# A change to a kernel

A Trainium2 kernel in raw Bass. Each change is traced through the code before it is run; then its result is given, and at the end why.

## The inputs

From the reference program:

~~~python
D_MODEL = 1024
BATCH = 1
SEQ = 512
DEPTH = 2
CHUNK = 64
Q_BLOCK = 128
HEAD_DIM = 64
HEADS_FOX = 6
HEADS_SB = 5
HEADS_DSA = 5
IDX_HEADS = 8
IDX_DIM = 64
DSA_TOPK_MAX = 256
D_FF = 4 * D_MODEL
PLE_DIM = 256
ROPE_THETA = 10000.0
LN_EPS = 1e-5
N_BRANCH = 3
NEG = -1e30
DEEPNORM_ALPHA = (2 * DEPTH) ** 0.25
DEEPNORM_BETA = (8 * DEPTH) ** -0.25
W_FOX = HEADS_FOX * HEAD_DIM
W_SB = HEADS_SB * HEAD_DIM
W_DSA = HEADS_DSA * HEAD_DIM
IN_SPLITS = (W_FOX, W_FOX, W_FOX, HEADS_FOX,
             W_SB, W_SB, W_SB,
             W_DSA, HEAD_DIM, HEAD_DIM,
             IDX_HEADS * IDX_DIM, IDX_DIM, IDX_HEADS,
             N_BRANCH * D_MODEL)
C_IN = sum(IN_SPLITS)
D_NSA = 512
D_LRU = 512
D_CONV = 512
D_MIX = D_NSA + D_LRU + D_CONV
N_HEADS = D_NSA // HEAD_DIM
N_KV = 2
N_REP = N_HEADS // N_KV
KV_W = N_KV * HEAD_DIM
L_CMP = 32
S_CMP = 16
CMP_HIDDEN = 256
L_SLC = 64
K_SEL = 16
WINDOW = 512
LRU_BLOCKS = 8
LRU_BLOCK_W = D_LRU // LRU_BLOCKS
LRU_CONV = 4
def setup_inputs(seed=0):
    out = dict(first_inputs(seed))
    for name, value in second_inputs(seed + 1).items():
        if name != "x":
            out[name + "_2"] = value
    return out
def setup_inputs(seed=0):
    import zlib
    import numpy as np
    out = dict(_drawn_inputs(seed))
    spreads = {}
    factors = {'b_forget': 2.748,
     'norm_g_2': 3.154,
     'b_gate_2': 22.011,
     'cmp_pos_2': 8.0,
     'lru_b_a_2': 25.983,
     'lru_b_i_2': 8.0,
     'conv_dw_b_2': 5.063,
     'conv_ln_g_2': 8.0,
     'conv_ln_b_2': 8.0,
     'final_g_2': 8.051,
     'lru_conv_b_2': 2.795}
    for name, (base, spread) in spreads.items():
        noise = np.random.default_rng([zlib.crc32(name.encode()), seed]).standard_normal(out[name].shape)
        drawn = base * np.exp(spread * noise) if base else spread * noise
        out[name] = __import__('jax').numpy.asarray(drawn.astype(out[name].dtype))
    for name, factor in factors.items():
        out[name] = (out[name] * factor).astype(out[name].dtype)
    return out
~~~

## The kernel

This version passes the check below. Parts that the changes do not touch are left out, as marked.

~~~python
from contextlib import ExitStack
import math
import numpy as np
import concourse.bass as bass
from concourse import mybir
F32 = mybir.dt.float32
F32R = mybir.dt.float32r
BF16 = mybir.dt.bfloat16
I32 = mybir.dt.int32
ALU = mybir.AluOpType
ACT = mybir.ActivationFunctionType
AX = mybir.AxisListType.X
P = 128
SEQ = 512
# ... lines 15 to 17 left out
HD = 64
SLOTS = 4
DEPTH = 2
NEG = -1e30
MARK = -3e38
ALPHA = (2 * DEPTH) ** 0.25
# ... lines 24 to 27 left out
A_IKF, A_S4D4Q, A_S4KDK, A_DKIK, A_DQ, A_IQ = 16, 17, 18, 19, 20, 22
A_NPROJ = 26
A_GATE = A_NPROJ
A_UP = A_GATE + 3 * KT
A_OUT = A_UP + KT
A_PLE = A_OUT + KT
A_FFN = A_PLE + 2
A_PG = A_FFN + 64
A_UNITS = A_PG + KT
assert A_UNITS % SLOTS == 0
A_GROUPS = A_UNITS // SLOTS
A_VT = (0, 1, 2, 3, 4, 5, A_IKF)
# ... lines 40 to 46 stand in the diff
STK_FILL = ((13, 3), (16, 2), (18, 2))
DSA_FILL = ((20, 2), (22, 1), (23, 1))
V_FOX, V_SB, V_S4, V_DSA, V_IW = 0, 384, 640, 704, 6 * P + 72
C_ID, C_ROT, C_TRI, C_CAUS, C_STRICT, C_ST01, C_CHUNK = (P * n for n in range(7))
C_QA = 7 * P
C_QB = C_QA + 6
C_KA = C_QB + 6
C_KB = C_KA + 1
C_N = C_KB + 1
PA_G1, PA_B1, PA_G2, PA_B2, PA_BF, PA_N = 0, 8, 16, 24, 32, 33
B_GA, B_GB = (0, 2, 4, 6), (1, 3, 5, 7)
# ... lines 58 to 62 left out
B_OUTL, B_OUTC, B_OUTN = 48, 52, 56
# ... lines 64 to 66 left out
CONV_K, LRU_K = 31, 4
UC_W, UP_W = CONV_K - 1 + SEQ, LRU_K - 1 + SEQ
NBLK = 31
NB2 = 2 * NBLK
RMS_EPS = 1e-6
PB_G, PB_BG, PB_BA, PB_BI, PB_LAM, PB_LCW, PB_LCB = 0, 8, 9, 13, 17, 21, 37
PB_DW, PB_DWB, PB_LNG, PB_LNB, PB_POS, PB_N = 41, 165, 169, 173, 177, 209
B_BANKED = tuple(u for u in range(B_UNITS) if not (B_CMPV <= u < B_CMPV + 4 or B_BD <= u < B_CMPK + 4 or u in (B_CMP2, B_CMP2 + 1)))
PB_FINAL, PB_INV = DEPTH * PB_N, DEPTH * PB_N + KT
class Plan:
    pass
def plan(nc, ctx):
    S = Plan()
    S.nc = nc
# ... lines 81 to 85 left out
    S.raw = [at(f"w_raw{s}", [P, W], F32, 4 * s) for s in range(SLOTS)]
    S.wh = [at(f"w_hi{s}", [P, W], F32R, 16 + 4 * s) for s in range(SLOTS)]
    S.wl = [at(f"w_lo{s}", [P, W], F32R, 32 + 4 * s) for s in range(SLOTS)]
    S.xh = at("x_hi", [P, KT * SEQ], F32R, 48)
    S.xl = at("x_lo", [P, KT * SEQ], F32R, 64)
    S.gates = at("gates", [P, 3 * KT * SEQ], F32, 80)
    S.ml = at("merged_lo", [P, KT * SEQ], F32R, 80)
    S.plep = at("ple_proj", [P, KT * SEQ], F32, 80)
    S.qkv = at("proj", [P, A_NPROJ * SEQ], F32, 96)
    S.t = at("ln_in", [P, KT * SEQ], F32, 96)
    S.yacc = at("ffn_sum", [P, KT * SEQ], F32, 96)
    S.praw = at("p_raw", [P, 2 * SEQ], F32, 112)
    S.ph = at("p_hi", [P, 2 * SEQ], F32R, 116)
    S.pl = at("p_lo", [P, 2 * SEQ], F32R, 120)
    S.r = [at(f"idx_relu{e}", [P, SEQ], F32, 96 + 2 * e) for e in range(2)]
    S.sacc = at("idx_sum", [P, 9 * P], F32, 100)
    S.nz = [at(f"neg_abs{e}", [P, n], F32, kb) for e, n, kb in ((0, 3 * P, WK + 16.5), (1, SEQ, 128))]
    S.score = at("idx_score", [P, 9 * P], F32, 140)
    S.dmask = at("sparse_mask", [P, 9 * P], BF16, 144.5)
    S.rh = at("rhs_hi", [P, KT * SEQ], F32R, 130)
    S.rl = at("rhs_lo", [P, KT * SEQ], F32R, 146)
    S.vt = at("v_tok", [P, QB * A_NVT * P], F32, 148)
    S.otok = at("o_tok", [P, QB * D], F32, 162)
    S.mh = at("merged_hi", [P, KT * SEQ], F32R, 162)
    S.cos = at("cos", [P, SEQ], F32, 178)
    S.sin = at("sin", [P, SEQ], F32, 180)
    S.con = at("constants", [P, C_N], F32, 182)
    S.ones = at("ones", [P, P], F32, 185.75)
    S.negones = at("neg_ones", [P, P], F32, 186.25)
    S.idb = at("ident_bf", [P, P], BF16, 186.75)
    S.causb = at("causal_bf", [P, P], BF16, 187)
    S.strictb = at("strict_bf", [P, P], BF16, 187.25)
    S.chunkb = at("chunk_bf", [P, P], BF16, 187.5)
    S.wk = [at(f"work{n}", [P, SEQ], F32, WK + 2 * n) for n in range(8)]
    S.sp = at("softplus_sum", [P, 11 * P], F32, WK + 6)
    S.stk_w = at("stick_weights", [P, 10 * P], F32, WK + 11.5)
    S.c = at("log_f_sum", [P, SEQ], F32, WK + 16)
# ... lines 123 to 126 left out
    S.prmA = small("params_a", DEPTH * PA_N)
    S.cur = small("params_cur", PA_N)
    S.nm = [small(f"neg_max{e}", 1) for e in range(4)]
    S.top = [small(f"top8_{b}", 8) for b in range(3)]
    S.tick = small("tick", 32)
    S.eps = small("ln_eps", 1)
    S.res = at("residual", [P, KT * SEQ], F32, 80)
    S.q = at("b_q", [P, 4 * SEQ], F32, 96)
    S.kv = {n: at(f"b_{n}", [P, SEQ], F32, 104 + 2 * i) for i, n in enumerate(("kc", "ks", "kw", "vc", "vs", "vw", "gl"))}
    S.vbd = at("cmp_values", [P, 2 * 4 * HD], F32, 110)
    S.vtok = {"s": at("b_vs_tok", [P, SEQ], F32, 174.75), "w": at("b_vw_tok", [P, SEQ], F32, 112)}
    S.gate = at("b_gate_tok", [P, QB * 3 * B_HEADS], F32, 116)
    S.cm = at("cmp_norm", [P, 2 * QB * B_HEADS], F32, 116.5)
    S.mnh, S.mnl = at("nsa_hi", [P, 4 * SEQ], F32R, 142), at("nsa_lo", [P, 4 * SEQ], F32R, 118)
    S.zl, S.zc, S.zn = (at(f"silu_z_{n}", [P, 4 * SEQ], F32, 118 + 8 * i) for i, n in enumerate(("lru", "conv", "nsa")))
    S.uc = at("glu_out", [P, 4 * UC_W], F32, 142)
    S.cpt = at("cmp_turned", [P, 2 * SEQ], F32, 150.5)
    S.cacc = at("conv_sum", [P, 4 * SEQ], F32, 150.5)
    S.up = at("lru_in", [P, 4 * UP_W], F32, 158.5)
    S.la = at("lru_log_a", [P, 4 * SEQ], F32, 158.5)
    S.xc = at("lru_conv", [P, 4 * SEQ], F32, 166.75)
    S.xch, S.xcl = at("lru_conv_hi", [P, 4 * SEQ], F32R, 142), at("lru_conv_lo", [P, 4 * SEQ], F32R, 158.5)
    S.hkh, S.hkl = (at(f"cmp_hid_k_{n}", [P, 2 * NB2], F32R, 176.75 + d) for n, d in (("hi", 0), ("lo", 0.5)))
    S.kcb = at("cmp_keys", [P, HD], F32, 177.75)
    S.blk = [at(f"cmp_blocks_{n}", [P, 16 * NB2], F32, WK + kb) for kb, n in ((4, "k"), (0, "v"))]
    S.blkl = [at(f"cmp_blocks_{n}_lo", [P, 16 * NB2], F32R, WK + kb) for kb, n in ((4, "k"), (0, "v"))]
    S.blkh = [at(f"cmp_blocks_{n}_hi", [P, 16 * NB2], F32R, kb) for kb, n in ((122, "k"), (118, "v"))]
    S.lri, S.lrt = at("lru_i", [P, 4 * SEQ], F32, 142), at("lru_tmp", [P, 4 * SEQ], F32, 166.75)
    S.lnsq = [S.kv["vc"], S.kv["vw"], S.kv["kc"], S.wk[1]]
    S.lnstd = S.kv["vw"]
    S.unh, S.unl = at("un_hi", [P, 4 * SEQ], F32R, WK + 8), at("un_lo", [P, 4 * SEQ], F32R, 150.5)
    S.hvh, S.hvl = at("cmp_hid_v_hi", [P, SEQ], F32R, WK + 2), at("cmp_hid_v_lo", [P, SEQ], F32R, 104)
    S.pos = at("positions", [P, SEQ], I32, 166.75)
    S.tab = [at(f"angle{n}", [P, SEQ], F32, 118 + 2 * n) for n in range(4)]
    S.prmB = at("params_b", [P, SEQ], F32, WK + 16)
    S.cmask = small("cmp_mask", QB * 32)
    S.curB = small("params_b_cur", PB_N)
    S.lam = [small(f"lam{n}", 4) for n in range(5)]
    S.rg2, S.rs2 = small("gate_inv", 2), small("row_sums", 4)
    S.eps2, S.halfpi, S.tiny = small("rms_eps", 1), small("half_pi", 1), small("tiny", 1)
    S.ps = [nc.alloc_psum_tensor(f"bank{n}", [P, SEQ], F32) for n in range(8)]
    S.X = S.ps[4:]
    S.cmx, S.csum = ([S.X[3][:, 256 + 32 * n + 16 * h:256 + 32 * n + 16 * h + 16] for h in range(2)] for n in range(2))
    def sem(name):
        return ctx.enter_context(nc.semaphore(name))
    def ring(name):
        return [sem(f"{name}{s}") for s in range(SLOTS)]
    S.raw_landed, S.hi_ready, S.lo_ready = ring("raw_landed"), ring("hi_ready"), ring("lo_ready")
    S.unit_done, S.bank_free = ring("unit_done"), ring("bank_free")
    S.sem = sem
    S.con_landed = sem("con_landed")
# ... lines 178 to 184 stand in the diff
    S.logf_in = sem("logf_in")
    S.logf_out = sem("logf_out")
    S.idx_ready = sem("idx_ready")
    S.relu_done = sem("relu_done")
    S.idx_acc = sem("idx_acc")
    S.mask_ready = sem("mask_ready")
    S.fox_staged = sem("fox_staged")
    S.fox_aug = sem("fox_aug")
    S.stk_z = sem("stk_z")
    S.stk_na = sem("stk_na")
    S.stk_ln = sem("stk_ln")
    S.stk_sp = sem("stk_sp")
    S.stk_c = sem("stk_c")
    S.stk_a = sem("stk_a")
    S.stk_o = sem("stk_o")
    S.stk_oev = sem("stk_oev")
    S.ot_ready = sem("ot_ready")
    S.ot_hi = sem("ot_hi")
    S.ot_done = sem("ot_done")
    S.merge_x = sem("merge_x")
    S.merge_done = sem("merge_done")
    S.t_ready = sem("t_ready")
    S.ln_mean = sem("ln_mean")
    S.ln_off, S.ln_offsq, S.ln_v = sem("ln_off"), sem("ln_offsq"), sem("ln_v")
    S.ple_in, S.ple_out = sem("ple_in"), sem("ple_out")
    S.ln_d = sem("ln_d")
    S.norm_sq = sem("norm_sq")
    S.norm_var = sem("norm_var")
    S.norm_std = sem("norm_std")
    S.norm_y = sem("norm_y")
    S.norm_hi = sem("norm_hi")
    S.ffn_act = sem("ffn_act")
    S.ffn_h = sem("ffn_h")
    S.p_landed = sem("p_landed")
    S.p_ready = sem("p_ready")
    S.y_ready = sem("y_ready")
    S.out_done = sem("out_done")
    S.pb_landed = sem("pb_landed")
# ... lines 223 to 286 left out
def cols(t, j, n=SEQ, w=None):
    w = n if w is None else w
    return t[:, j * n:j * n + w] if isinstance(j, int) else t[:, bass.ds(j * n, w)]
def pe_unit(S, pe, u, g, out, rh, rl, ready=None, n0=0, bank=None):
    s = u % SLOTS
    pe.wait_ge(S.lo_ready[s], g + 1)
    pe.wait_ge(S.bank_free[s], g + 1 if bank is None else bank)
# ... lines 294 to 297 left out
    return S.last
def pe_side_by_side(S, pe, us, g, rh, rl, ready, n0, banks=None, free=None):
    for k in range(KT):
        pe.wait_ge(ready, n0 + k + 1)
        for u in us:
            s = u % SLOTS
            if k == 0:
                pe.wait_ge(S.lo_ready[s], g + 1)
                pe.wait_ge(S.bank_free[s], banks[s] if banks else g + 1)
# ... lines 307 to 309 left out
            if k == KT - 1:
                S.last.then_inc(S.unit_done[s], 1)
# ... lines 312 to 315 left out
            free(u % SLOTS)
        pe_unit(S, pe, u, g, S.ps[u % SLOTS][:, :], rh, rl,
                bank=banks[u % SLOTS] if banks else None).then_inc(S.unit_done[u % SLOTS], 1)
def pe_tile(S, s, w, out, rh, rl, k, first, last, lo=0, hi=P):
    nc = S.nc
    wh, wl = (t[s][lo:hi, w * P:(w + 1) * P] for t in (S.wh, S.wl))
    xh, xl = (t[lo:hi, k * SEQ:(k + 1) * SEQ] if isinstance(k, int) else t[lo:hi, bass.ds(k * SEQ, SEQ)] for t in (rh, rl))
    nc.tensor.matmul(out, wh, xh, start=first, stop=False)
    nc.tensor.matmul(out, wh, xl, start=False, stop=False)
    S.last = nc.tensor.matmul(out, wl, xh, start=False, stop=last)
def act_split(S, act, u, g):
# ... lines 327 to 338 stand in the diff
def pool_program(S, pool):
    nc = S.nc
    def splits(n, first):
        with pool.Fori(0, n) as g:
            for s in range(SLOTS):
                pool_split(S, pool, s, first + g)
    splits(DEPTH * A_GROUPS, 0)
    for L in range(DEPTH):
        first = B_BD // SLOTS
        splits(first, GB(L, 0))
        for s in range(2):
# ... lines 350 to 355 left out
        last = B_OUTL // SLOTS
        splits(last - first - 1, GB(L, B_BD + SLOTS))
# ... lines 358 to 368 left out
        splits(B_GROUPS - last - 1, GB(L, B_OUTC))
    for s in range(SLOTS):
        pool_split(S, pool, s, DEPTH * (A_GROUPS + B_GROUPS))
class Pair:
    def __init__(self, S, n, b, key, mask, value, bank, heads=(0, 1), gate=None, first=None, begins=True, ends=True, depth=2):
# ... lines 374 to 380 left out
        self.first = first
# ... lines 382 to 385 left out
def half(e):
    return slice(64 * e, 64 * e + 64)
def count_before(pairs, n, e=0):
    return sum(len(h.heads) for h in pairs[:n]) + sum(x < e for x in pairs[n].heads)
def pairs_pe(S, pe, Z, h0, p0, pairs, ident, fill, ready, depth=2):
# ... lines 391 to 412 left out
    def values(n):
# ... lines 414 to 417 left out
        terms = [h.first] if h.first else []
# ... lines 419 to 428 left out
    for n in range(N):
        staged = n + 1 < N and any(True for _ in ready(n + 1, "scores"))
# ... lines 431 to 466 left out
def pairs_dve(S, dve, Z, h0, p0, pairs, after):
# ... lines 468 to 473 left out
    def scale(n):
        h = pairs[n]
        lo, hi = h.heads[0], h.heads[-1] + 1
        r = S.rg2[:, lo:hi]
        dve.wait_ge(Z.p, h0 + count_before(pairs, n) + len(h.heads))
        nc.vector.reciprocal(r, S.rs2[:, 2 * h.par + lo:2 * h.par + hi])
# ... lines 480 to 501 left out
def vt_head(S, k, col, head):
    c = k * A_NVT * P + col + head * HD
    return S.vt[:, c:c + HD]
def tile_rows(S, u, half):
    return S.qkv[64 * half:64 * half + 64, u * SEQ:(u + 1) * SEQ]
# ... lines 507 to 519 left out
def nsa_pairs(S):
    pairs = []
    for n in range(4 * QB * 2):
# ... lines 523 to 525 left out
        def compressed(e, t=t, b=b):
            c = (2 * b + e) * P
            return S.vbd[:, (4 * e + t) * HD:(4 * e + t + 1) * HD], S.cpt[:, c:c + P]
        gate = S.gate[:, :].rearrange("p (b e t c) -> p b e t c", b=QB, e=2, t=B_REP)[:, b, :, t, 1 + br]
        pairs.append(Pair(S, n, b, lambda e, t=t, b=b, w=w, k=k: (S.q[half(e), t * SEQ + b * P:t * SEQ + w], k[half(e), 0:w]),
                          (S.causb[:, :], b * P), lambda e, x, v=v: v[:, x * P + e * HD:x * P + (e + 1) * HD],
                          (S.ps[3], S.X[3])[t % 2], gate=gate, first=None if br else compressed, begins=not br, ends=br == 1))
    return pairs
def cols2(t, c0, i, stride, w):
    return t[:, c0 + i * stride:c0 + i * stride + w] if isinstance(i, int) else t[:, bass.ds(i * stride + c0, w)]
# ... lines 536 to 543 left out
def stk_pe(S, pe, n0, h0, heads, fill=None):
# ... lines 545 to 564 left out
    for m in range(N):
# ... lines 566 to 576 left out
        nc.tensor.matmul(bank[:, 0:w], S.con[:, C_TRI:C_TRI + P], S.sp[:, sp_col(i, e):sp_col(i, e) + w], start=False,
                         stop=False, skip_group_check=True)
        for j in range(i + 1, QB):
            wj = SEQ - j * P
            nc.tensor.matmul(bank[:, w - wj:w], S.negones[:, :], S.sp[:, sp_col(j, e):sp_col(j, e) + wj], start=False,
# ... lines 582 to 604 left out
def stk_dve(S, dve, n0, h0, outs, between=None):
# ... lines 606 to 611 left out
    def step(m):
# ... lines 613 to 615 left out
        return e, n, S.nz[m % 2][:, 0:w], S.sp[:, sp_col(i, e):sp_col(i, e) + w], stk_bank(S, m)[:, 0:w]
    def parts(m):
        e, n, t, sp, z = step(m)
# ... lines 619 to 621 left out
        nc.vector.tensor_scalar(sp, z, 0.0, None, ALU.max)
        dve.drain()
        nc.vector.scalar_tensor_tensor(out=t, in0=sp, scalar=-2.0, in1=z, op0=ALU.mult, op1=ALU.add).then_inc(S.stk_na, 1)
    def softplus(m):
        _, _, t, sp, _ = step(m)
        dve.wait_ge(S.stk_ln, n0 + m + 1)
        nc.vector.tensor_tensor(sp, sp, t, ALU.add)
        dve.drain()
        nc.vector.tensor_tensor(sp[:, 0:P], sp[:, 0:P], S.con[:, C_ST01:C_ST01 + P], ALU.mult).then_inc(S.stk_sp, 1)
# ... lines 631 to 643 left out
def stk_v(S, col, i):
    return lambda kt: cols2(S.vt, kt * A_NVT * P + col, i, 2 * HD, HD)
# ... lines 646 to 712 left out
def ln_dve(S, dve, n0, t, last=False):
    nc = S.nc
    tiles = [seq(t, j) for j in range(KT)]
# ... lines 716 to 718 left out
    def center(j):
        nc.vector.tensor_tensor(tiles[j], tiles[j], S.X[2][:, :], ALU.subtract)
# ... lines 721 to 723 left out
    for j in range(KT + 2):
        if j < KT:
            nc.vector.tensor_tensor(tiles[j], tiles[j], S.X[3][:, :], ALU.mult).then_inc(S.norm_y, 1)
        if j + 1 < KT:
            center(j + 1)
        if j >= 2 and not last:
# ... lines 730 to 734 left out
ROPE = [(A_IKF, 0, 64), (A_S4D4Q, 64, 128), (A_S4KDK, 64, 128)] + [(u, 0, P) for u in range(A_DQ, A_NPROJ)]
def idx_steps():
    return [(b, h) for b in range(1, QB) for h in range(IDX_HEADS)]
def GA(L, u, i=0):
    return L * A_GROUPS + u // SLOTS + i
def gate_fill(S, pe, L, i, first, tiles):
    for x in tiles:
        j, k = divmod(x, KT)
        u = A_GATE + first + j
        s = u % SLOTS
        if k == 0:
            pe.wait_ge(S.lo_ready[s], GA(L, u, i) + 1)
            pe.wait_ge(S.bank_free[(u - 2) % SLOTS], GA(L, u - 2, i) + 2)
        pe_tile(S, s, k, S.ps[u % 2][:, :], S.xh, S.xl, k, k == 0, k == KT - 1)
        if k == KT - 1:
            S.last.then_inc(S.unit_done[s], 1)
def gate_share(S, pe, L, fill, c, calls):
    first, units = fill
    n = units * KT
    gate_fill(S, pe, L, 0, first, range(n * c // calls, n * (c + 1) // calls))
def gate_ends(fill, calls):
    n = fill[1] * KT
    return [next(c for c in range(calls) if n * (c + 1) // calls >= KT * (j + 1)) for j in range(fill[1])]
SC0 = [None, 0, 2 * P, 5 * P]
def a_tensor(S, pe):
    nc = S.nc
    ident = S.con[:, C_ID:C_ID + P]
    for L in range(DEPTH):
        G = lambda u, i=0: L * A_GROUPS + u // SLOTS + i
# ... lines 764 to 776 stand in the diff
            if v >= 2:
                pe.wait_ge(S.vt_done, L * A_NVT + v - 1)
            for t in range(QB):
                m = nc.tensor.transpose(S.X[2 + v % 2][:, t * P:(t + 1) * P],
                                        S.qkv[:, tile * SEQ + t * P:tile * SEQ + (t + 1) * P], ident)
                if v == A_NVT - 1 and t == 0:
                    m.then_inc(S.unit_done[A_SPARE % SLOTS], 1)
            m.then_inc(S.vt_ready, 1)
        wide = 3 if L else 2
# ... lines 786 to 795 stand in the diff
        pe.wait_ge(S.rope_done, (L + 1) * len(ROPE))
        pe.wait_ge(S.dup_ready, (L + 1) * 2)
        for n, (b, h) in enumerate(idx_steps()):
            if n >= 4:
                pe.wait_ge(S.relu_done, L * 24 + n - 3)
            k = tile_rows(S, A_IKF, 0) if h % 2 == 0 else tile_rows(S, A_DKIK, 1)
            q = tile_rows(S, A_IQ + h // 2, h % 2)
            w = (b + 1) * P
            m = nc.tensor.matmul(S.X[n % 4][:, 0:w], q[:, b * P:w], k[:, 0:w], start=True, stop=True)
            m.then_inc(S.idx_ready, 1)
            if n % 2 == 1:
                gate_share(S, pe, L, IDX_FILL, n // 2, 12)
# ... lines 808 to 818 left out
        for i in range(2):
            stk_pe(S, pe, (L * 5 + i * 2) * QB, L * 5 + i * 2,
                   [(tile_rows(S, A_SQ + i, e), tile_rows(S, A_SK + i, e), stk_v(S, V_SB + e * HD, i), e) for e in range(2)],
# ... lines 822 to 836 left out
        for i in range(2):
            for jj in range(4):
                u = A_UP + jj
                s = u % SLOTS
                pe.wait_ge(S.lo_ready[s], G(u, i) + 1)
                pe.wait_ge(S.bank_free[s], G(u, i) + 1)
                pe.wait_ge(S.merge_x, L * KT + i * 4 + jj + 1)
                XS, XD = S.X[2 * (jj % 2)][:, :], S.X[2 * (jj % 2) + 1][:, :]
                for n, (k, out, first, last, lo, hi) in enumerate((
# ... lines 846 to 850 left out
                    pe_tile(S, s, k, out, S.rh, S.rl, k, first, last, lo, hi)
# ... lines 852 to 860 left out
        def ple_free(d, o):
            if o < 3:
                pe.wait_ge(S.ple_out, L * 6 + 3 * d + o + 1)
            else:
                pe.wait_ge(S.bank_free[(A_PLE + d) % SLOTS], G(A_PLE + d) + 2)
        pe.wait_ge(S.p_ready, L + 1)
        for u in (A_OUT + 6, A_OUT + 7):
            pe.wait_ge(S.bank_free[u % SLOTS], G(u) + 2)
        pe.wait_ge(S.bank_free[(A_PLE + 1) % SLOTS], G(A_PLE + 1) + 1)
        for u in (A_PLE, A_PLE + 1):
            s = u % SLOTS
            pe.wait_ge(S.lo_ready[s], G(u) + 1)
            if u == A_PLE:
                pe.wait_ge(S.bank_free[s], G(u) + 1)
            for o in range(4):
# ... lines 876 to 879 left out
                S.last.then_inc(S.ple_in if o < 3 else S.unit_done[s], 1)
# ... lines 881 to 883 left out
        def ffn_out(q):
            with pe.Fori(0, 2) as i:
# ... lines 886 to 889 left out
        with pe.Fori(1, 4) as q:
            with pe.Fori(0, 2) as i:
# ... lines 892 to 896 left out
def a_scalar(S, act, T):
    nc = S.nc
    def take(u, g, out, func, banks=SLOTS, scale=1.0):
        s = u % SLOTS
        act.wait_ge(S.unit_done[s], g + 1)
        nc.scalar.activation(out, S.ps[u % banks][:, :], func, scale=scale).then_inc(S.bank_free[s], 1)
        act_split(S, act, u, g)
    for s in range(SLOTS):
        act.wait_ge(S.raw_landed[s], 16)
        nc.scalar.activation(S.wh[s][:, :], S.raw[s][:, :], ACT.Copy).then_inc(S.hi_ready[s], 1)
    for L in range(DEPTH):
        G = lambda u, i=0: L * A_GROUPS + u // SLOTS + i
        vt = S.vt[:, :].rearrange("p (t c) -> p t c", t=QB)
        scaled = (*range(A_FQ, A_FQ + 3), *range(A_SQ, A_SQ + 2), A_S4D4Q, *range(A_DQ, A_DQ + 2))
        for u, tile in enumerate(A_ORDER):
            take(u, G(u), cols(S.qkv, tile), ACT.Copy, scale=HD ** -0.5 if tile in scaled else 1.0)
# ... lines 913 to 919 left out
            if u == 8:
                act.wait_ge(S.rope_done, L * len(ROPE) + 3)
                nc.scalar.activation(tile_rows(S, A_DKIK, 1), tile_rows(S, A_IKF, 0), ACT.Copy).then_inc(S.dup_ready, 1)
                nc.scalar.activation(tile_rows(S, A_DKIK, 0), tile_rows(S, A_S4KDK, 1), ACT.Copy).then_inc(S.dup_ready, 1)
            for v in VT_AT.get(u - 1, ()):
# ... lines 925 to 936 left out
        def fox_stage(e, i):
            src = S.qkv[64 * e:64 * e + 64, :]
            for t, u in ((e, A_FQ), (2 + e, A_FK)):
                nc.scalar.activation(S.wk[t][0:64, :], cols2(src, u * SEQ, i, SEQ, SEQ), ACT.Copy).then_inc(S.fox_staged, 1)
        act.wait_ge(S.rope_done, (L + 1) * len(ROPE))
# ... lines 942 to 978 left out
        for n, k in enumerate(OUT_ORDER):
            if k in DSA_TILE:
                act.wait_ge(S.dsa.out, L * 3 + DSA_TILE.index(k) + 1)
            nc.scalar.activation(seq(S.rh, k), otok(S, k), ACT.Copy).then_inc(S.ot_hi, 1)
        with act.Fori(0, 2) as i:
# ... lines 984 to 1007 left out
        def ple_take(d, o):
# ... lines 1009 to 1013 left out
            nc.scalar.activation(cols(S.plep, 4 * d + o), S.ps[o][:, :], ACT.Copy).then_inc(S.ple_out if o < 3 else S.bank_free[s], 1)
# ... lines 1015 to 1019 left out
        ln_act(S, act, L * 2, S.t, PA_G1, PA_B1, lambda j: [ple_take(d, o) for d, o in ple_share.get(j, ())])
        def ffn(q):
            with act.Fori(0, 2) as i:
                for j in range(SLOTS):
# ... lines 1024 to 1027 left out
                    nc.scalar.activation(S.wk[j % 2][:, :], S.ps[s][:, :], ACT.Relu).then_inc(S.bank_free[s], 1)
# ... lines 1029 to 1031 left out
            with act.Fori(0, 2) as i:
# ... lines 1033 to 1036 left out
        if L == DEPTH - 1:
            act.dma_start(S.prmB[:, :], T["prm_b"]).then_inc(S.pb_landed, 16)
            act.dma_start(S.pos[:, :], T["pos"].to_broadcast([P, SEQ])).then_inc(S.pb_landed, 16)
        with act.Fori(0, 3) as q:
            ffn(q)
        if L == DEPTH - 1:
            act.wait_ge(S.ang_ready, 1)
            nc.scalar.activation(S.sin[:, :], S.tab[2][:, :], ACT.Sin)
            nc.scalar.activation(S.cos[:, :], S.tab[3][:, :], ACT.Sin, scale=-1.0, bias=S.halfpi[:, :]).then_inc(S.tab_ready, 1)
        ffn(3)
        for x in range(KT):
# ... lines 1048 to 1051 left out
            nc.scalar.activation(S.wk[4 + x % 2][:, :], S.ps[s][:, :], ACT.Tanh, scale=0.5).then_inc(S.bank_free[s], 1)
# ... lines 1053 to 1062 left out
        if L < DEPTH - 1:
# ... lines 1064 to 1076 left out
def b_rope_tables(S, dve):
    nc = S.nc
    ang, k, r = (S.tab[n][:, :] for n in range(3))
# ... lines 1080 to 1082 left out
    nc.vector.tensor_copy(ang, S.pos[:, :])
    dve.drain()
    nc.vector.tensor_scalar(ang, ang, S.prmB[:, PB_INV:PB_INV + 1], None, ALU.mult)
    dve.drain()
    nc.vector.tensor_scalar(k, ang, 1 / (2 * math.pi), magic, ALU.mult, ALU.add)
# ... lines 1088 to 1090 left out
    nc.vector.scalar_tensor_tensor(out=r, in0=k, scalar=-two_pi[0], in1=ang, op0=ALU.mult, op1=ALU.add)
    for part in two_pi[1:]:
        dve.drain()
        nc.vector.scalar_tensor_tensor(out=r, in0=k, scalar=-part, in1=r, op0=ALU.mult, op1=ALU.add)
    dve.drain()
    nc.vector.tensor_scalar(r, r, 3.1415925, -3.1415925, ALU.min, ALU.max)
    dve.drain()
    nc.vector.scalar_tensor_tensor(out=S.tab[3][:, :], in0=r, scalar=-1.0, in1=r, op0=ALU.mult, op1=ALU.max).then_inc(S.ang_ready, 1)
def a_vector(S, dve):
    nc = S.nc
    for L in range(DEPTH):
# ... lines 1102 to 1108 stand in the diff
        nc.vector.scalar_tensor_tensor(out=na, in0=f, scalar=-1.0, in1=f, op0=ALU.mult, op1=ALU.min).then_inc(S.logf_in, 1)
# ... lines 1110 to 1118 stand in the diff
        dve.wait_ge(S.logf_out, L + 1)
        nc.vector.scalar_tensor_tensor(out=f, in0=f, scalar=0.0, in1=na, op0=ALU.min, op1=ALU.subtract)
        dve.drain()
        nc.vector.tensor_tensor_scan(na, S.wk[4][64:128, :], f, 0.0, ALU.mult, ALU.add)
        dve.drain()
        nc.vector.tensor_copy(f, na)
        for e in range(2):
            nc.vector.tensor_scalar(S.wk[2 + e][64:128, :], na, S.con[64:128, C_KA:C_KA + 1], S.con[64:128, C_KB:C_KB + 1],
                                    ALU.mult, ALU.add)
        def fox_rows(e, i):
            qa, qb = cols2(S.con[64:128, :], C_QA + e, i, 2, 1), cols2(S.con[64:128, :], C_QB + e, i, 2, 1)
# ... lines 1130 to 1133 left out
        dve.wait_ge(S.bank_free[A_SPARE % SLOTS], G(A_SPARE) + 1)
# ... lines 1135 to 1153 left out
        def out_tile(Z, n0, bank, tile, rows=slice(0, P)):
            dve.wait_ge(Z.o, n0)
            nc.vector.tensor_copy(otok(S, tile)[rows, :], bank[rows, :]).then_inc(Z.out, 1)
# ... lines 1157 to 1185 left out
        with dve.Fori(0, 2) as i:
            for jj in range(4):
# ... lines 1188 to 1192 left out
                nc.vector.scalar_tensor_tensor(out=a, in0=cols(S.gates, i * 4 + jj), scalar=1.0, in1=S.ps[s][:, :],
                                               op0=ALU.add, op1=ALU.mult).then_inc(S.bank_free[s], 1)
# ... lines 1195 to 1212 left out
        for x in range(KT):
# ... lines 1214 to 1217 left out
            nc.vector.scalar_tensor_tensor(out=t, in0=seq(S.xh, x).bitcast(F32), scalar=ALPHA,
                                           in1=S.ps[s][:, :], op0=ALU.mult, op1=ALU.add).then_inc(S.bank_free[s], 1)
# ... lines 1220 to 1230 left out
        def ffn(q):
            with dve.Fori(0, 2) as i:
# ... lines 1233 to 1239 left out
            with dve.Fori(0, 2) as i:
                for j in range(SLOTS):
# ... lines 1242 to 1245 left out
                    nc.vector.tensor_tensor(y, y, S.ps[s][:, :], ALU.add).then_inc(S.bank_free[s], 1)
        with dve.Fori(0, 2) as q:
            ffn(q)
        if L == DEPTH - 1:
            b_rope_tables(S, dve)
        with dve.Fori(2, 4) as q:
            ffn(q)
        for x in range(KT):
            u = A_PG + x
            s = u % SLOTS
            dve.wait_ge(S.bank_free[s], G(u) + 2)
# ... lines 1257 to 1264 left out
        ln_dve(S, dve, L * 2 + 1, S.yacc, L == DEPTH - 1)
def GB(L, u, i=0):
    return DEPTH * A_GROUPS + L * B_GROUPS + u // SLOTS + i
def BF(L, u, i=0):
    s = u % SLOTS
    mine = [v for v in B_BANKED if v % SLOTS == s]
    return 1 + DEPTH * A_GROUPS + L * len(mine) + sum(v < u for v in mine) + i
def seq(t, j):
    return t[:, j * SEQ:(j + 1) * SEQ]
def norm(n):
    return 2 * DEPTH + n
# ... lines 1276 to 1310 left out
def two_outputs_pe(S, pe, L, u, rh, rl, k0, ready=None, n0=0):
    s = u % SLOTS
    pe.wait_ge(S.lo_ready[s], GB(L, u) + 1)
    pe.wait_ge(S.bank_free[s], BF(L, u))
    if u < B_OUTL:
        pe.wait_ge(S.bank_free[s - 2], BF(L, B_OUTL + s - 2))
    if u == B_OUTN + 3:
        pe.wait_ge(S.bank_free[0], BF(L, B_OUTN) + 1)
# ... lines 1319 to 1323 left out
    S.last.then_inc(S.unit_done[s], 1)
def out_fill(S, pe, L, i, n):
# ... lines 1326 to 1333 left out
    if k == 0:
        pe.wait_ge(S.lo_ready[j], g + 1)
        pe.wait_ge(S.first_added, L * 8 + i * 4 + j + 1)
    if k == 4:
        pe.wait_ge(S.bank_free[(j - 1) % SLOTS], BF(L, B_OUTL + j - 1, i) + 1 if j else BF(L, B_OUTL + 3, i))
    pe_tile(S, j, k, S.ps[o][:, :], S.xh, S.xl, i * 4 + kk, kk == 0, kk == 3)
    if k == 3:
        S.last.then_inc(S.first_out, 1)
    if k == KT - 1:
        S.last.then_inc(S.unit_done[j], 1)
def out_add(S, dve, L, i, j, o):
# ... lines 1345 to 1349 left out
    S.nc.vector.tensor_tensor(r, r, S.ps[o][:, :], ALU.add).then_inc(S.bank_free[j] if o else S.first_added, 1)
# ... lines 1351 to 1353 left out
def b_tensor(S, pe):
    nc = S.nc
    ident = S.con[:, C_ID:C_ID + P]
    for j in range(KT):
        rms_pe(S, pe, 0, j)
    for L in range(DEPTH):
# ... lines 1360 to 1366 left out
        def rot(n):
            if n >= 2:
                pe.wait_ge(S.b_rope_done, L * NROPE + n - 1)
            nc.tensor.matmul(S.X[3 - n % 2][:, :], S.con[:, C_ROT:C_ROT + P], rope_tiles(S)[n], start=True,
                             stop=True).then_inc(S.b_rot_ready, 1)
        def cmp1(u, kv, q, out):
            s = u % SLOTS
            pe.wait_ge(S.lo_ready[s], GB(L, u) + 1)
# ... lines 1375 to 1383 left out
        def turn_hidden(n, kv):
            pe.wait_ge(S.hid_act, L * 2 + n + 1)
            for m in range(2):
                mm = nc.tensor.matmul(S.X[2 + kv][:, m * HD:m * HD + NB2],
# ... lines 1388 to 1390 left out
        with pe.Fori(0, 5) as i:
            pe_group(S, pe, 0, GB(L, 0, i), S.xh, S.xl, S.x_ready, KT * 2 * DEPTH + L * KT,
                     [BF(L, s, i) for s in range(SLOTS)])
        dense(20)
        pe.wait_ge(S.bank_free[B_G % SLOTS], BF(L, B_G) + 1)
# ... lines 1396 to 1402 left out
        rot(0)
        dense(B_ZC[0])
        pe.wait_ge(S.gl_done, L + 1)
        rot(1)
        dense(B_ZC[1])
        rot(2)
        dense(B_ZC[2])
        pe.wait_ge(S.bank_free[B_ZC[1] % SLOTS], BF(L, B_ZC[1]) + 1)
# ... lines 1411 to 1413 left out
        pe.wait_ge(S.bank_free[B_ZC[2] % SLOTS], BF(L, B_ZC[2]) + 1)
# ... lines 1415 to 1421 left out
        pe.wait_ge(S.lo_ready[s], GB(L, B_BD) + 1)
        pe.wait_ge(S.lc_done, L * 4 + 4)
        for t in range(4):
# ... lines 1425 to 1432 left out
            S.last.then_inc(S.lru_ready if t < 3 else S.unit_done[s], 1)
        pe.wait_ge(S.b_rope_done, L * NROPE + 2)
        rot(3)
        rot(4)
# ... lines 1437 to 1446 left out
        rot(5)
        rot(6)
# ... lines 1449 to 1455 left out
        pe.wait_ge(S.lo_ready[s], GB(L, B_CMP2) + 1)
# ... lines 1457 to 1465 left out
        pe.wait_ge(S.lo_ready[s], GB(L, B_CMP2 + 1) + 1)
        for g in range(2):
            for m in range(2):
                wh, wl = (t[s][:, m * P:m * P + HD] for t in (S.wh, S.wl))
                bh, bl = (t[:, (2 * m + g) * P:(2 * m + g + 1) * P] for t in (S.hvh, S.hvl))
                for i, (a, b) in enumerate(((bh, wh), (bh, wl), (bl, wh))):
                    mm = nc.tensor.matmul(S.X[3][:, P + g * HD:P + (g + 1) * HD], a, b, start=(m == 0 and i == 0),
# ... lines 1473 to 1511 left out
def b_scalar(S, act, T):
    nc = S.nc
    def take(L, u, i, out, func, **kw):
        s = u % SLOTS
        act.wait_ge(S.unit_done[s], GB(L, u, i) + 1)
        nc.scalar.activation(out, S.ps[s][:, :], func, **kw).then_inc(S.bank_free[s], 1)
# ... lines 1518 to 1521 left out
    for L in range(DEPTH):
        rms_act(S, act, L)
        act.wait_ge(S.x_ready, KT * (1 + 2 * DEPTH) + L * KT)
# ... lines 1525 to 1536 left out
        def cut_blocks(kv, name):
            for g in range(2):
                for l2 in range(2):
                    src = S.kv[name][64 * g:64 * g + 64, :]
                    o = S.blk[kv][64 * l2:64 * l2 + 64, :].rearrange("p (a g n) -> p a g n", a=16, g=2)[:, :, g, :]
                    for half in range(2):
                        i = src[:, 16 * half:16 * half + 16 * NBLK].rearrange("p (n a l) -> p a n l", a=8, l=2)[:, :, :, l2]
# ... lines 1544 to 1547 left out
        def z(units, tiles, j):
            take(L, units[j], 0, seq(tiles, j), ACT.Silu)
# ... lines 1550 to 1552 left out
        take(L, B_Q, 0, seq(S.q, 0), ACT.Copy, scale=HD ** -0.5)
        take(L, B_Q + 1, 0, seq(S.q, 1), ACT.Copy, scale=HD ** -0.5)
# ... lines 1555 to 1557 left out
        for j in (2, 3):
            take(L, B_Q + j, 0, seq(S.q, j), ACT.Copy, scale=HD ** -0.5)
# ... lines 1560 to 1651 left out
    rms_root(S, act, DEPTH)
def free_bank(S, dve, u):
    s = u % SLOTS
    S.nc.vector.memset(S.tick[:, 24 + s:25 + s], 0.0).then_inc(S.bank_free[s], 1)
# ... lines 1656 to 1678 left out
def b_vector(S, dve):
# ... lines 1680 to 1682 left out
    for L in range(DEPTH):
# ... lines 1684 to 1694 left out
        def glu(j):
            u = B_GB[j]
            dve.wait_ge(S.bank_free[u % SLOTS], BF(L, u) + 1)
# ... lines 1698 to 1702 left out
        for pair in ((0, 1), (2, 3)):
# ... lines 1704 to 1710 left out
            with dve.Fori(0, (CONV_K - 4) // 3) as i:
                for k in range(1, 4):
                    for t in pair:
                        stt(out=S.X[t % 2][:, :], in0=S.uc[:, bass.ds(i * 3 + (k + t * UC_W), SEQ)],
                            scalar=S.curB[:, bass.ds(i * 3 + (k + PB_DW + t * CONV_K), 1)], in1=S.X[t % 2][:, :],
# ... lines 1716 to 1730 left out
        def rope(n):
            t, a, b = rope_tiles(S)[n], S.wk[4 + n % 2][:, :], S.wk[6 + n % 2][:, :]
            nc.vector.tensor_tensor(a, t, S.cos[:, :], ALU.mult)
            dve.wait_ge(S.b_rot_ready, L * NROPE + n + 1)
            nc.vector.tensor_tensor(b, S.X[3 - n % 2][:, :], S.sin[:, :], ALU.mult)
            dve.drain()
            nc.vector.tensor_tensor(t, a, b, ALU.add).then_inc(S.b_rope_done, 1)
        def block(kv):
            dve.wait_ge(S.blk_raw[kv], L + 1)
            raw = S.blk[kv][:, :]
            t = raw.rearrange("p (a n) -> p a n", a=16)
# ... lines 1742 to 1744 left out
            nc.vector.tensor_copy(S.blkh[kv][:, :], raw)
            dve.drain()
            nc.vector.tensor_tensor(S.blkl[kv][:, :], raw, S.blkh[kv][:, :].bitcast(F32), ALU.subtract).then_inc(S.blk_ready, 1)
        rope(0)
        block(1)
        for pair in ((0, 1), (2, 3)):
            for k in range(LRU_K):
                for t in pair:
                    src, w, bank = S.up[:, t * UP_W + k:t * UP_W + k + SEQ], col(PB_LCW + t * LRU_K + k), S.X[t % 2][:, :]
                    if k == 0:
                        dve.wait_ge(S.bank_free[(B_U + t) % SLOTS], BF(L, B_U + t) + 1)
                        nc.vector.tensor_scalar(bank, src, w, col(PB_LCB + t), ALU.mult, ALU.add)
                    elif k < LRU_K - 1:
                        stt(out=bank, in0=src, scalar=w, in1=bank, op0=ALU.mult, op1=ALU.add)
                    else:
                        stt(out=seq(S.xc, t), in0=src, scalar=w, in1=bank, op0=ALU.mult, op1=ALU.add).then_inc(S.lc_done, 1)
# ... lines 1761 to 1778 left out
        def split_hidden(n, kv):
            dve.wait_ge(S.hid_turned, L * 2 + n + 1)
            h = S.X[2 + kv][:, 0:2 * HD].rearrange("p (m n) -> p m n", m=2)[:, :, 0:NB2]
# ... lines 1782 to 1786 left out
            else:
# ... lines 1788 to 1790 left out
                rep = lambda x, i: x[:, i * P:(i + 1) * P].rearrange("p (j n) -> p j n", j=4)[:, :, 0:NBLK]
                one = lambda i: h[:, i // 2, (i % 2) * NBLK:(i % 2 + 1) * NBLK].unsqueeze(1).to_broadcast([P, 4, NBLK])
                for i in range(4):
                    nc.vector.tensor_copy(rep(S.hvh, i), one(i))
                dve.drain()
                for i in range(4):
                    m = nc.vector.tensor_tensor(rep(S.hvl, i), one(i), rep(S.hvh, i).bitcast(F32), ALU.subtract)
# ... lines 1798 to 1810 left out
        for g in range(2):
            for t in range(4):
                m = nc.vector.tensor_copy(S.vbd[32 * t:32 * t + 32, (4 * g + t) * HD:(4 * g + t + 1) * HD],
                                          S.X[3][32 * t:32 * t + 32, P + g * HD:P + (g + 1) * HD])
# ... lines 1815 to 1889 left out
    dve.wait_ge(S.norm_std, norm(DEPTH) + 1)
# ... lines 1891 to 1893 left out
def prime(S, dve, sems):
    for n, sm in enumerate([sm for sm, times in sems for _ in range(times)]):
        S.nc.vector.memset(S.tick[:, n:n + 1], 0.0).then_inc(sm, 1)
def setup_sync(S, sp, T):
    for s in range(SLOTS):
        sp.dma_start(S.raw[s][:, :], T["w"][s]).then_inc(S.raw_landed[s], 16)
        c = slice(2 * s * SEQ, 2 * (s + 1) * SEQ)
        sp.dma_start(S.t[:, c], T["x"][:, c]).then_inc(S.x_landed[s], 16)
    for dst, src in ((S.con, T["con"]), (S.cos, T["cos"]), (S.sin, T["sin"]), (S.prmA, T["prm_a"]), (S.cmask, T["cmask"])):
        sp.dma_start(dst[:, :], src).then_inc(S.con_landed, 16)
def setup_vector(S, dve):
    nc = S.nc
    prime(S, dve, [(b, 1) for b in S.bank_free] + [(S.stk_oev, 1), (S.first_added, 1), (S.mc_ready, 1), (S.merge_x, 2), (S.ffn_h, 2), (S.y_ready, 2)])
# ... lines 1907 to 1919 left out
    for dst, c in ((S.idb, C_ID), (S.causb, C_CAUS), (S.strictb, C_STRICT), (S.chunkb, C_CHUNK)):
        nc.vector.tensor_copy(dst[:, :], S.con[:, c:c + P])
def program(nc, T, out):
    with ExitStack() as ctx:
        S = plan(nc, ctx)
        groups = T["w"].shape[0] // SLOTS
        block = ctx.enter_context(nc.Block())
        @block.sync
        def _(sp):
            setup_sync(S, sp, T)
            sp_stream(S, sp, T["w"], groups)
            for j in range(KT):
                sp.wait_ge(S.y_done, j + 1)
                sp.dma_start(out[:, j * SEQ:(j + 1) * SEQ], seq(S.res, j)).then_inc(S.out_done, 16)
            sp.wait_ge(S.out_done, 16 * KT)
        @block.gpsimd
        def _(pool):
            pool_program(S, pool)
        @block.tensor
        def _(pe):
# ... lines 1940 to 1942 left out
        def _(act):
# ... lines 1944 to 1946 left out
        def _(dve):
# ... lines 1948 to 1957 left out
def units_a(a, l):
# ... lines 1959 to 1967 left out
    proj = [proj[t] for t in A_ORDER + (A_DKIK,)]
# ... lines 1969 to 1977 left out
def units_b(a, l):
# ... lines 1979 to 1982 left out
    q = q.reshape(D, 2, B_REP, HD).transpose(0, 2, 1, 3).reshape(D, 512)
# ... lines 1984 to 1986 left out
    zl, zc, zn = units_of(zl), units_of(zc), units_of(zn.reshape(D, 2, B_REP, HD).transpose(0, 2, 1, 3).reshape(D, 512))
# ... lines 1988 to 1996 left out
    c2[1, 0:256, 0:HD] = w2[1]
# ... lines 1998 to 2003 left out
    won = wo[:512].reshape(2, B_REP, HD, D).transpose(1, 0, 2, 3).reshape(512, D)
# ... lines 2005 to 2009 left out
def params_b(a):
    out = np.zeros((P, SEQ), np.float32)
    def tiles(v, n):
        return np.asarray(v).reshape(n, P).T
    for l in range(DEPTH):
        c = out[:, l * PB_N:(l + 1) * PB_N]
        c[:, PB_G:PB_G + KT] = tiles(a["norm_g_2"][l], KT)
        c[0:3 * B_HEADS, PB_BG] = np.asarray(a["b_gate_2"][l])
        for at, name in ((PB_BA, "lru_b_a_2"), (PB_BI, "lru_b_i_2"), (PB_LAM, "lru_lam_2"), (PB_LCB, "lru_conv_b_2"),
                         (PB_DWB, "conv_dw_b_2"), (PB_LNG, "conv_ln_g_2"), (PB_LNB, "conv_ln_b_2")):
            c[:, at:at + 4] = tiles(a[name][l], 4)
# ... lines 2021 to 2023 left out
    out[:, PB_FINAL:PB_FINAL + KT] = tiles(a["final_g_2"], KT)
    out[:, PB_INV] = np.tile(np.float32(10000.0) ** (-np.arange(0, HD, 2, dtype=np.float32) / np.float32(HD)), 4)
    return out
def cmp_mask():
    t = np.arange(P)[:, None, None] + P * np.arange(QB)[None, :, None]
    n = np.arange(32)[None, None, :]
    return np.where((16 * n + 31 <= t) & (n < NBLK), 0.0, NEG).astype(np.float32).reshape(P, QB * 32)
def constants():
    c = np.zeros((P, C_N), np.float32)
    i, j = np.arange(P)[:, None], np.arange(P)[None, :]
    c[:, C_ID:C_ID + P] = i == j
    half, same = HD // 2, i // HD == j // HD
    c[:, C_ROT:C_ROT + P] = np.where(same & (i == j + half), -1.0, np.where(same & (i == j - half), 1.0, 0.0))
    c[:, C_TRI:C_TRI + P] = np.where(i >= j, -1.0, 0.0)
    c[:, C_CAUS:C_CAUS + P] = np.where(j > i, NEG, 0.0)
    c[:, C_STRICT:C_STRICT + P] = np.where(i >= j, NEG, 0.0)
    c[:, C_ST01:C_ST01 + P] = i < j
    c[:, C_CHUNK:C_CHUNK + P] = np.where(j // 64 > i // 64, NEG, 0.0)
    for h in range(6):
        c[96 + h, C_QA + h] = 1.0
        c[64 + h, C_QB + h] = 1.0
    c[64:96, C_KA] = -1.0
    c[96:, C_KB] = 1.0
    return c
def rope_constants():
# ... lines 2049 to 2055 stand in the diff
        for c, name in ((PA_G1, "ln1_g"), (PA_B1, "ln1_b"), (PA_G2, "ln2_g"), (PA_B2, "ln2_b")):
            prm[:, l, c:c + KT] = np.asarray(a[name][l]).reshape(KT, P).T
        prm[64:70, l, PA_BF] = np.asarray(a["b_forget"][l])
        prm[96:102, l, PA_BF] = np.asarray(a["b_forget"][l])
    cos, sin = rope_constants()
    units = [u for l in range(DEPTH) for u in units_a(a, l)] + [u for l in range(DEPTH) for u in units_b(a, l)]
    units += [np.zeros((P, KT * P), np.float32)] * SLOTS
    return {
        "x": feature_major(np.asarray(a["x"])[0]),
        "p": np.stack([feature_major(np.asarray(a["p"])[l, 0]) for l in range(DEPTH)]),
        "w": np.stack(units), "con": constants(), "cos": cos, "sin": sin, "prm_a": prm.reshape(P, -1),
        "prm_b": params_b(a), "cmask": cmp_mask(), "pos": np.asarray(a["positions_2"]),
    }
def kernel(**inputs):
# ... lines 2070 to 2073 left out
    T = {k: nc.dram_tensor(k, v.shape, mybir.dt.from_np(v.dtype), kind="ExternalInput").ap() for k, v in arrays.items()}
# ... lines 2075 to 2079 left out
~~~

## The check

Each version is built for the chip and then run in the instruction-level simulator with its race detector on. The run must end, and the outputs must be finite and agree with the reference within bounds. A version can fail by a data race, a semaphore race, a deadlock, NaN or inf, wrong values, a read of memory that it has not written, or a refusal by the build. The simulator fills memory that was never written with NaN and refuses most reads of bytes that still belong to an earlier tile.

## Change 1, to the kernel above

~~~diff
--- before.py
+++ after.py
@@ -40,7 +40,7 @@
 A_NVT = len(A_VT)
 A_ORDER = (16, 17, 18, 20, 21, 22, 23, 24, 25, 0, 1, 2, 3, 4, 5, 6, 7, 8, 9, 10, 11, 12, 13, 14, 15)
 A_SPARE = 25
-ROT_AT = {3: (0, 1), 5: (2, 3), 7: (4, 5), 9: (6, 7), 10: (8,)}
+ROT_LAG = 8
 VT_AT = {11: (0, 1), 13: (2, 3), 15: (4, 5), 23: (6,)}
 IDX_FILL = (0, 4)
 FOX_FILL = ((4, 3), (7, 3), (10, 3))
@@ -178,7 +178,7 @@
     S.x_landed = ring("x_landed")
     S.x_ready = sem("x_ready")
     S.dup_ready = sem("dup_ready")
-    S.rot_ready = sem("rot_ready")
+    S.rot_landed = [sem(f"rot_landed{e}") for e in range(2)]
     S.rope_done = sem("rope_done")
     S.vt_ready = sem("vt_ready")
     S.vt_done = sem("vt_done")
@@ -327,12 +327,38 @@
     s = u % SLOTS
     act.wait_ge(S.raw_landed[s], 16 * (g + 2))
     S.nc.scalar.activation(S.wh[s][:, :], S.raw[s][:, :], ACT.Copy).then_inc(S.hi_ready[s], 1)
+def rot_count(L, n):
+    rows = lambda tiles: sum(hi - lo for _, lo, hi in tiles)
+    return 16 * (L * rows(ROPE[n % 2::2]) + rows(ROPE[n % 2:n + 1:2])) // 32
+def sp_rot(S, sp, L, n):
+    tile, lo, hi = ROPE[n]
+    u = A_ORDER.index(tile)
+    sp.wait_ge(S.bank_free[u % SLOTS], GA(L, u) + 2)
+    if n >= 2:
+        sp.wait_ge(S.rope_done, L * len(ROPE) + n - 1)
+    for r in range(lo, hi, 32):
+        other = r ^ 32
+        sp.dma_start(S.wk[2 + n % 2][r:r + 32, :], S.qkv[other:other + 32, tile * SEQ:(tile + 1) * SEQ]).then_inc(S.rot_landed[n % 2], 16)
 def sp_stream(S, sp, w_dram, groups):
-    with sp.Fori(1, groups) as g:
-        for s in range(SLOTS):
-            sp.wait_ge(S.lo_ready[s], g)
-            src = w_dram[bass.ds(g * SLOTS + s, 1), :, :].rearrange("a p n -> (a p) n")
-            sp.dma_start(S.raw[s][:, :], src).then_inc(S.raw_landed[s], 16)
+    def load(s, g, index):
+        sp.wait_ge(S.lo_ready[s], g)
+        sp.dma_start(S.raw[s][:, :], w_dram[index, :, :].rearrange("a p n -> (a p) n")).then_inc(S.raw_landed[s], 16)
+    def loads(first, last):
+        with sp.Fori(first, last) as g:
+            for s in range(SLOTS):
+                load(s, g, bass.ds(g * SLOTS + s, 1))
+    done = 1
+    for L in range(DEPTH):
+        first, last = L * A_GROUPS + ROT_LAG // SLOTS, L * A_GROUPS + -(-(ROT_LAG + len(ROPE)) // SLOTS)
+        loads(done, first)
+        for g in range(first, last):
+            for s in range(SLOTS):
+                n = (g - L * A_GROUPS) * SLOTS + s - ROT_LAG
+                if n < len(ROPE):
+                    sp_rot(S, sp, L, n)
+                load(s, g, slice(g * SLOTS + s, g * SLOTS + s + 1))
+        done = last
+    loads(done, groups)
 def pool_split(S, pool, s, g):
     pool.wait_ge(S.hi_ready[s], g + 1)
     S.nc.gpsimd.tensor_tensor(S.wl[s][:, :], S.raw[s][:, :], S.wh[s][:, :].bitcast(F32), ALU.subtract).then_inc(S.lo_ready[s], 1)
@@ -764,13 +790,6 @@
         def taken(tile):
             u = A_ORDER.index(tile)
             pe.wait_ge(S.bank_free[u % SLOTS], G(u) + 2)
-        def rot(n):
-            tile = ROPE[n][0]
-            taken(tile)
-            if n >= 2:
-                pe.wait_ge(S.rope_done, L * len(ROPE) + n - 1)
-            nc.tensor.matmul(S.X[n % 2][:, :], S.con[:, C_ROT:C_ROT + P], S.qkv[:, tile * SEQ:(tile + 1) * SEQ],
-                             start=True, stop=True).then_inc(S.rot_ready, 1)
         def turn_v(v):
             tile = A_VT[v]
             taken(tile)
@@ -786,10 +805,8 @@
         pe_side_by_side(S, pe, range(wide), G(0), S.xh, S.xl, S.x_ready, L * 2 * KT)
         for u in range(wide, len(A_ORDER)):
             pe_unit(S, pe, u, G(u), S.ps[u % SLOTS][:, :], S.xh, S.xl).then_inc(S.unit_done[u % SLOTS], 1)
-            if L == 0 and u == min(ROT_AT):
+            if L == 0 and u == min(VT_AT):
                 pe.wait_ge(S.con_landed, 16 * 5)
-            for n in ROT_AT.get(u, ()):
-                rot(n)
             for v in VT_AT.get(u, ()):
                 turn_v(v)
         pe.wait_ge(S.vt_done, (L + 1) * A_NVT)
@@ -1102,7 +1119,7 @@
         G = lambda u, i=0: L * A_GROUPS + u // SLOTS + i
         nc.vector.tensor_copy(S.cur[:, :], cols(S.prmA, L, PA_N))
         dve.drain()
-        dve.wait_ge(S.rot_ready, L * len(ROPE) + 1)
+        dve.wait_ge(S.rot_landed[0], rot_count(L, 0))
         f, na = S.c[64:128, :], S.wk[5][64:128, :]
         nc.vector.tensor_scalar(f, S.qkv[64:128, A_IKF * SEQ:(A_IKF + 1) * SEQ], S.cur[64:128, PA_BF:PA_BF + 1], None, ALU.add)
         dve.drain()
@@ -1110,9 +1127,9 @@
         for n, (u, lo, hi) in enumerate(ROPE):
             t = S.qkv[lo:hi, u * SEQ:(u + 1) * SEQ]
             a, b = S.wk[n % 2][lo:hi, :], S.wk[2 + n % 2][lo:hi, :]
-            dve.wait_ge(S.rot_ready, L * len(ROPE) + n + 1)
+            dve.wait_ge(S.rot_landed[n % 2], rot_count(L, n))
             nc.vector.tensor_tensor(a, t, S.cos[lo:hi, :], ALU.mult)
-            nc.vector.tensor_tensor(b, S.X[n % 2][lo:hi, :], S.sin[lo:hi, :], ALU.mult)
+            nc.vector.tensor_tensor(b, b, S.sin[lo:hi, :], ALU.mult)
             dve.drain()
             nc.vector.tensor_tensor(t, a, b, ALU.add).then_inc(S.rope_done, 1)
         nc.vector.memset(S.wk[4][64:128, :], 1.0)
@@ -2049,7 +2066,8 @@
     inv = np.float32(10000.0) ** (-np.arange(32, dtype=np.float32) / np.float32(32))
     ang = (np.arange(SEQ, dtype=np.float32)[:, None] * inv[None, :]).astype(np.float32)
     rep = lambda t: np.ascontiguousarray(np.tile(t.T, (4, 1)).astype(np.float32))
-    return rep(np.cos(ang)), rep(np.sin(ang))
+    sign = np.where(np.arange(P) % HD < HD // 2, -1, 1).astype(np.float32)[:, None]
+    return rep(np.cos(ang)), rep(np.sin(ang)) * sign
 def arrays_of(a):
     prm = np.zeros((P, DEPTH, PA_N), np.float32)
     for l in range(DEPTH):
~~~

### Trace

1. The diff, in order.
 - `ROT_AT` goes and `ROT_LAG = 8` comes.
 - Semaphore `rot_ready` is replaced by two semaphores `rot_landed`.
 - `rot_count` and `sp_rot` are new. SP copies 32-row blocks of `S.qkv` into `S.wk[2]` or `S.wk[3]`. `sp_stream` is split into loops with unrolled groups between them.
 - PE loses `rot(n)`, which was a matmul into `S.X[0]`/`S.X[1]` and a wait on `rope_done`.
 - PE's `con_landed` wait moves from u = 3 to u = 11.
 - DVE waits on `rot_landed` and multiplies `b` in place by sin.
 - `rope_constants` puts a sign on sin.

2. Does the sign reproduce the rotation? `C_ROT` holds -1 where `i == j + half` and +1 where `i == j - half`. So out[j] is -x[j+32] for j%64 < 32 and x[j-32] otherwise. The copy uses `other = r ^ 32`: 0↔32, 64↔96. The sign is -1 for `np.arange(P) % HD < HD // 2`. Row 5 gives x[37]·(-sin) and row 40 gives x[8]·sin. Both agree. The product is still float32 of shape [128, 512].

3. Who else reads `S.sin`? The printed `rope(n)` in `b_vector` still multiplies by `S.sin` what PE's `rot(n)` in `b_tensor` makes with `C_ROT`, which carries its own sign. Before that, `nc.scalar.activation(S.sin[:, :], S.tab[2][:, :], ACT.Sin)` rewrites the table unsigned at L = 1, so the sign is not applied twice.

4. Counts. `ROPE` has 9 entries with 64, 64, 64 and then six times 128 rows. Even entries are n = 0, 2, 4, 6, 8: 512 rows, 16 DMAs, 256 per layer. Odd entries: 448 rows, 14 DMAs, 224 per layer. `rot_count(0,0)` = 32 matches two DMAs. `rot_count(0,4)` = 16·256//32 = 128, from 2+2+4 DMAs. `rot_count(1,0)` = 16·576//32 = 288 = 256+32. `rot_count(1,8)` = 512, the full total.

5. Can a later DMA fill an earlier count? The Trainium skill's DMA page warns that two in-flight DMAs on one semaphore can satisfy an intermediate count. Here the DMAs of one n are awaited as a full sum. Those of n+2 are issued only after `rope_done` ≥ L·9+n+1, meaning rope n has finished, and rope n itself waited for its full count. At L = 1, n = 0 comes after all layer 0 counts were consumed, since PE waited for `(L + 1) * len(ROPE)`. The count is unambiguous.

6. Source data. `sp_rot` waits `bank_free[u % SLOTS]` ≥ `GA(L,u)+2`. The primed 1 plus one increment per take makes 2 mean that unit u in group 0 was copied to its tile. n = 0..8 sit at positions 0..8 in `A_ORDER`; for n = 8, slot 0, group 2, the wait is 4. The DMA reads only within rows lo..hi, and rope n overwrites `t` only after the landing. The forget logits read from tile `A_IKF` rows 64:128 come after `rot_landed[0]`, whose DMA was issued after that take.

7. Destination data. For n ≥ 2, the wait `rope_done` ≥ L·9+n-1 covers rope n-2, the last reader of that `wk`; its increment is on the final add after a drain. For n = 2 at L = 0 the wait is 1. After the loop DVE writes `S.wk[2 + e][64:128]`, and ACT stages `S.wk[t][0:64]` after all rope increments, by which time all copies have landed. At L = 1, n = 0 and 1 have no rope wait. The take of layer 1 unit 0 follows PE's wait for all eight `x_ready` of the layer, hence the end of layer 0's normalisation; its left-out details on `wk` are not shown. PE's earlier reads also precede in its order.

8. DVE's writes to `wk[5]`, `S.c` and `wk[0]` at L = 1 formerly followed PE through `rot_ready`. Now the chain is PE unit 0, ACT take, SP wait, DMA, DVE. It is as strong for earlier PE reads.

9. What did PE lose? `rot(n)` gave PE rope ordering. `turn_v(6)` at u = 23 transposes the whole of tile `A_IKF`, whose rows 0:64 rope 0 rewrites, and `taken` covers only the projection. Is the rope write ordered? ACT at u == 8 waits `rope_done` ≥ L·9+3 and then takes u = 9. PE unit 13 waits `bank_free[1]` ≥ `G(13)+1`, which needs take(9). So by u = 23 PE is behind rope 0. The other turned tiles 0..5 are not roped. The index matmuls keep their full `rope_done` and `dup_ready` waits. `X[0]` and `X[1]` merely lose users.

10. Does the moved `con_landed` wait still cover PE's first use of `ident`? `min(VT_AT)` is 11, and `turn_v` for u = 11 follows the wait. Projections before it do not use `con`. DVE's constants wait is in left-out setup lines, before printed copies out of `S.con`; with five DMAs on one semaphore only 80 is a meaningful wait.

11. Stream coverage. `A_UNITS` is 26+24+8+8+2+64+8 = 140, so `A_GROUPS` = 35. L = 0: first 2, last 0+ceil(17/4) = 5. `loads(1,2)`, then groups 2, 3, 4, where n = 0..3, 4..7, 8. L = 1: `loads(5,37)`, groups 37..39, then `loads(40, groups)`. Every group from 1 is loaded once.

12. Deadlock? Before `sp_rot(n)`, units through n+7 are issued. `sp_rot(0)` needs take(0). `load(0,2)` needs `lo_ready[0]` ≥ 2, the split of unit 4 after take(0). `sp_rot(4)` needs take(4) and rope 2; DVE's loop depends only on landings. ACT's act_split at u = 8 needs unit 12 raw, loaded right after `sp_rot(4)`. `sp_rot(8)` needs take(8), whose increment precedes that split, and rope 6. Take(12)'s split needs unit 16, loaded after `sp_rot(8)`, which needs only older work. A left-out ACT wait on `logf_in` would need only `sp_rot(0)`, reachable after take(0). At L = 1, `load(s,36)` needs splits made with layer 0's last takes. No cycle appears.

13. Legality. The copies are fp32, SBUF to SBUF, 32 partitions through dim 0, issued from SP with no cast. The DVE product has `b` and sin starting at the same lo, so in one quadrant. One semaphore is added net and no memory.

14. Forecast: no fault was followed to a failure. The riskiest access is PE's transpose of the roped `A_IKF` tile, closed by `act.wait_ge(S.rope_done, L * len(ROPE) + 3)` and the `bank_free` chain. The residual risk lies in left-out users of `wk[2]`, `wk[3]` and the old sin. A pass is expected.

Verdict before the run: it passes the check (chance of passing: 88 in 100).

### Result

The version passed the check. It also gave the right result on a Trainium2 chip.

## Why change 1 passed

A near version failed with a semaphore race:

~~~text
SemaphoreRace: SP (I-212) increments semaphore 127:rot_landed from 32 to 48 and is not ordered after DVE (I-15137)'s wait for it >= 32, which can be met by SP (I-207) (incremented it to 16), SP (I-208) (incremented it to 32) and also by SP (I-208) (incremented it to 32) and this update: on hardware the wait may pass after either.
~~~

From that version to this one:

~~~diff
--- before.py
+++ after.py
@@ -179,5 +179,5 @@
     S.x_ready = sem("x_ready")
     S.dup_ready = sem("dup_ready")
-    S.rot_landed = sem("rot_landed")
+    S.rot_landed = [sem(f"rot_landed{e}") for e in range(2)]
     S.rope_done = sem("rope_done")
     S.vt_ready = sem("vt_ready")
@@ -330,5 +330,5 @@
 def rot_count(L, n):
     rows = lambda tiles: sum(hi - lo for _, lo, hi in tiles)
-    return 16 * (L * rows(ROPE) + rows(ROPE[:n + 1])) // 32
+    return 16 * (L * rows(ROPE[n % 2::2]) + rows(ROPE[n % 2:n + 1:2])) // 32
 def sp_rot(S, sp, L, n):
     tile, lo, hi = ROPE[n]
@@ -339,5 +339,5 @@
     for r in range(lo, hi, 32):
         other = r ^ 32
-        sp.dma_start(S.wk[2 + n % 2][r:r + 32, :], S.qkv[other:other + 32, tile * SEQ:(tile + 1) * SEQ]).then_inc(S.rot_landed, 16)
+        sp.dma_start(S.wk[2 + n % 2][r:r + 32, :], S.qkv[other:other + 32, tile * SEQ:(tile + 1) * SEQ]).then_inc(S.rot_landed[n % 2], 16)
 def sp_stream(S, sp, w_dram, groups):
     def load(s, g, index):
@@ -1120,5 +1120,5 @@
         nc.vector.tensor_copy(S.cur[:, :], cols(S.prmA, L, PA_N))
         dve.drain()
-        dve.wait_ge(S.rot_landed, rot_count(L, 0))
+        dve.wait_ge(S.rot_landed[0], rot_count(L, 0))
         f, na = S.c[64:128, :], S.wk[5][64:128, :]
         nc.vector.tensor_scalar(f, S.qkv[64:128, A_IKF * SEQ:(A_IKF + 1) * SEQ], S.cur[64:128, PA_BF:PA_BF + 1], None, ALU.add)
@@ -1128,5 +1128,5 @@
             t = S.qkv[lo:hi, u * SEQ:(u + 1) * SEQ]
             a, b = S.wk[n % 2][lo:hi, :], S.wk[2 + n % 2][lo:hi, :]
-            dve.wait_ge(S.rot_landed, rot_count(L, n))
+            dve.wait_ge(S.rot_landed[n % 2], rot_count(L, n))
             nc.vector.tensor_tensor(a, t, S.cos[lo:hi, :], ALU.mult)
             nc.vector.tensor_tensor(b, b, S.sin[lo:hi, :], ALU.mult)
~~~

The easiest place to break is the count on which DVE waits for the copies. `sp_rot` for n = 1 waits only for `bank_free`; its `rope_done` wait starts at n = 2. Its copies can therefore be in flight together with those of n = 0.

Here the line ending in `.then_inc(S.rot_landed[n % 2], 16)` sends the two to different semaphores. The next user of the same one, n + 2, waits for `rope_done` to reach L·9 + n + 1. That increment follows DVE's wait for the full sum of n. `rot_count` sums the matching half of `ROPE`: 32 for n = 0, from two copies of 16.

The near version used one semaphore and `rows(ROPE[:n + 1])`. Its message says that DVE's wait for 32 can be met by I-207 and I-208, or by I-208 with I-212, which moves the count from 32 to 48. I-212 is likely the first copy of n = 1, and I-207 and I-208 the two of n = 0.

The deciding rule is in the message, and the DMA skill page agrees: two DMAs in flight on one semaphore can fill an intermediate count before the first has landed. DVE could then read unlanded rows of `S.wk[2]`. That harm on a chip was not run.

The trace in hindsight. The forecast was right. Step 5 decided it: full sum per n, and n + 2 held back by `rope_done`. It leaves unsaid that n + 1 is not held back behind n and does not disturb n's count only because it uses the other semaphore, though step 4 separates the even and odd totals.

Recounted: 256 and 224 per layer, 128, 288 and 512 in step 4; `A_UNITS` 140, 35 groups and loops 1 to 2, 5 to 37, from 40 in step 11; unit 12 after `sp_rot(4)` and unit 16 after `sp_rot(8)` in step 12.

Steps 7, 10 and 12 rested partly on left-out lines: other users of `wk`, DVE's constants wait, an ACT wait on `logf_in`. The pass settles these doubts for the checker; the chip run gave right values.

To carry over. When DMAs replace a producer and a consumer waits for intermediate counts, check that every DMA that can be in flight beside the awaited ones increments another semaphore, and that the next DMA on the same semaphore is ordered after the wait or after the increments that the wait counts.
